# A change to a kernel

A Trainium2 kernel in raw Bass. Each change is traced through the code before it is run; then its result is given, and at the end why.

## The inputs

From the reference program:

~~~python
D_MODEL = 2048
BATCH = 1
SEQ = 256
DEPTH = 1
CHUNK = 64
PLE_DIM = 256
DN_HEADS = 16
DN_HEAD_DIM = 128
DN_WIDTH = DN_HEADS * DN_HEAD_DIM
SHORT_CONV = 4
CONV_CH = D_MODEL
CONV_KERNEL = 31
N_BRANCHES = 2
EPS = 1e-6
IN_SIZES = (3 * DN_WIDTH,
            DN_WIDTH,
            DN_HEADS,
            DN_HEADS,
            2 * CONV_CH,
            CONV_CH,
            N_BRANCHES * D_MODEL)
IN_COLS = sum(IN_SIZES)
N_HEADS = 16
QK_NOPE_DIM = 128
ROPE_DIM = 64
V_HEAD_DIM = 128
Q_LORA_RANK = 512
KV_LORA_RANK = 512
MLA_WIDTH = N_HEADS * V_HEAD_DIM
CONV_WIDTH = D_MODEL
CONV_K = 3
ROPE_THETA = 10000.0
RMS_EPS = 1e-6
BLOCK_Q = 128
IN_SPLIT = [
    Q_LORA_RANK,
    KV_LORA_RANK,
    ROPE_DIM,
    MLA_WIDTH,
    CONV_WIDTH,
    CONV_WIDTH,
    CONV_WIDTH,
    CONV_WIDTH,
    D_MODEL,
    D_MODEL,
]
IN_TOTAL = sum(IN_SPLIT)
_drawn_inputs = setup_inputs
def setup_inputs(seed=0):
    out = dict(first_inputs(seed))
    for name, value in second_inputs(seed + 1).items():
        if name != "x":
            out[name + "_2"] = value
    return out
def setup_inputs(seed=0):
    import zlib
    import numpy as np
    out = dict(_drawn_inputs(seed))
    spreads = {}
    factors = {'b_gate': 8.0,
     'b_dw': 2.892,
     'ln_b': 6.536,
     'pre_norm_g_2': 2.822,
     'q_a_norm_g_2': 8.0,
     'kv_a_norm_g_2': 8.0,
     'post_norm_g_2': 5.432}
    for name, (base, spread) in spreads.items():
        noise = np.random.default_rng([zlib.crc32(name.encode()), seed]).standard_normal(out[name].shape)
        drawn = base * np.exp(spread * noise) if base else spread * noise
        out[name] = __import__('jax').numpy.asarray(drawn.astype(out[name].dtype))
    for name, factor in factors.items():
        out[name] = (out[name] * factor).astype(out[name].dtype)
    return out
~~~

## The kernel

This version passes the check below. Parts that the changes do not touch are left out, as marked.

~~~python
from contextlib import ExitStack
import concourse.bass as bass
from concourse import mybir
ALU = mybir.AluOpType
ACT = mybir.ActivationFunctionType
AX = mybir.AxisListType
F32 = mybir.dt.float32
F32R = mybir.dt.float32r
I32 = mybir.dt.int32
P = 128
TOK = 256
TT = TOK // P
# ... lines 13 to 28 left out
SEQ_CHUNK = 64
# ... lines 30 to 33 left out
NCH = TOK // SEQ_CHUNK
SCAN = 2 * (NCH - 1)
CHUNK_ROWS = [slice(c * SEQ_CHUNK, (c + 1) * SEQ_CHUNK) for c in range(TOK // 2 // SEQ_CHUNK)]
# ... lines 37 to 141 left out
        self.eng, self.sem, self.n = eng, sem, 0
# ... lines 143 to 145 left out
    def wait(self, lag=0):
# ... lines 147 to 160 left out
def build_layer(nc, t, out):
# ... lines 162 to 164 left out
    def sem(name):
        if name not in sems:
            sems[name] = ctx.enter_context(nc.semaphore(name))
        return sems[name]
# ... lines 169 to 186 left out
    with ctx:
# ... lines 188 to 192 left out
        lvl = sb("lvl", [P, LEVELS, SEQ_CHUNK])
        m1u = sb("m1u", [P, SEQ_CHUNK])
        tri_c, ident_c = sb("tri_c", [P, SEQ_CHUNK]), sb("ident_c", [P, SEQ_CHUNK])
# ... lines 196 to 253 left out
        with ExitStack() as st:
# ... lines 255 to 271 left out
            decT, xs, bf, uinv, tinv = [s1(n, [P, TT, GH, SEQ_CHUNK]) for n in ("decT", "xs", "bf", "uinv", "tinv")]
            qkT = s1("qkT", [P, TT, GH, SEQ_CHUNK])
            state = s1("state", [P, GH, DK])
            oh, ol = s1("oh", [P, GH, TOK], F32R), s1("ol", [P, GH, TOK], F32R)
            gm, us, wT, otok, osq = xs, qd, kbT, qT, kT
# ... lines 277 to 324 left out
        X = ctx.enter_context(nc.psum_tensor("aux", [P, 4, NB], F32))
# ... lines 326 to 328 left out
        def used(ph, hl, i=0):
# ... lines 330 to 334 left out
        def _(sp):
# ... lines 336 to 345 left out
            def load_block(ph, bl, w, col, i=0, cl=None):
                cl = 4 * bl if cl is None else cl
                for c in range(KT // CHUNK_KT):
                    load(ph, cl + c, w[:, CHUNK_KT * c:CHUNK_KT * (c + 1), bass.ds(col, NB)], i)
# ... lines 350 to 396 left out
            with sp.Fori(0, NJ) as i:
# ... lines 398 to 402 left out
                for n, col in enumerate((C2_CG, C2_CIN, C2_ZC, C2_BG)):
                    load_block(ph, None, w_in2, i * NB + col, i, cl=4 + 4 * n)
# ... lines 405 to 419 left out
        def _(pool):
# ... lines 421 to 444 left out
            for m in (same, tri_incl, strict_lo):
                c.link(g.memset(m[:], 1.0))
                v = m[:].rearrange("p (b s) -> p b s", s=SEQ_CHUNK)
                c.link(g.affine_select(out=v, in_=v, compare_op=ALU.is_ge, fill=0.0, base=0,
                                       pattern=[[-SEQ_CHUNK, P // SEQ_CHUNK], [0, SEQ_CHUNK]], channel_multiplier=1))
                c.link(g.affine_select(out=v, in_=v, compare_op=ALU.is_ge, fill=0.0, base=SEQ_CHUNK - 1,
                                       pattern=[[SEQ_CHUNK, P // SEQ_CHUNK], [0, SEQ_CHUNK]], channel_multiplier=-1))
# ... lines 452 to 456 left out
            for n in range(2):
                c.link(g.memset(half_ones[n * SEQ_CHUNK:(n + 1) * SEQ_CHUNK, n, :], 1.0))
# ... lines 459 to 473 left out
            for rows_ in CHUNK_ROWS:
                c.inc(g.tensor_copy(lvl[rows_], lvl_wide[rows_, :, rows_]))
                c.inc(g.tensor_copy(m1u[rows_], m1u_wide[rows_, rows_]))
                c.inc(g.tensor_copy(tri_c[rows_], tri_incl[rows_, rows_]))
# ... lines 478 to 529 left out
            def delta_out(d):
                pool.wait_ge(sem("oT_lo"), 2 * (d + 1))
# ... lines 532 to 636 left out
        def _(act):
# ... lines 638 to 648 left out
            def sig(ins, name, value):
                ins.then_inc(sem(name), 1)
                act.wait_ge(sem(name), value)
# ... lines 652 to 838 left out
            def delta(hl, dv):
# ... lines 840 to 862 left out
                if hl == 16:
                    bank_copies(us, (0, 1), "uw_done", dv, "uw_ready", 4)
                    for n, r in enumerate(CHUNK_ROWS):
                        act.wait_ge(sem("uw_done"), dv(4, TT + n + 1))
                        sig(nc.scalar.copy(wT[:, :, :, r].rearrange("p t h i -> p (t h) i"), X[:, 2 + n].rearrange("p (m i) -> p m i", i=SEQ_CHUNK)),
# ... lines 868 to 888 left out
                if hl == 30:
                    act.wait_ge(sem("oT_tr"), dv(1, 1))
                    for q in range(2):
                        sig(A(oh[:, 2 * q:2 * q + 2], X[:, q].rearrange("p (a b) -> p a b", a=2), ACT.Copy, scale=pc2[:, R2_DN:R2_DN + 1]),
                            "oT_hi", dv(2, q + 1))
# ... lines 894 to 1153 left out
        def _(dve):
            c = Chain(dve, sem("dve_order"))
            V = nc.vector
            TC2 = TT * GH
            def sig(ins, name, value):
                ins.then_inc(sem(name), 1)
                dve.wait_ge(sem(name), value)
# ... lines 1161 to 1169 left out
            def over(ap, n):
                return ap.unsqueeze(2).to_broadcast([P, ap.shape[1], n])
            def rep(ap, n):
                return ap.unsqueeze(1).to_broadcast([P, n, ap.shape[1]])
            th = lambda tile: tile[:].rearrange("p t h d -> p (t h) d")
            col = lambda k: dcol[:, k].rearrange("p t h -> p (t h)")
            flat = lambda tile: tile[:].rearrange("p a b -> p (a b)")
            banks = lambda b: X[:, b:b + 2].rearrange("p b (h d) -> p (b h) d", h=GH)
            chunks = lambda b: X[:, b].rearrange("p (m d) -> p m d", d=SEQ_CHUNK)
# ... lines 1179 to 1248 left out
            def decays_in():
# ... lines 1250 to 1254 left out
                c.link(V.tensor_tensor(a_in, ba[:, :, HEADS:2 * HEADS], rep(ba_const[:, 1, :], TT), ALU.add))
# ... lines 1256 to 1259 left out
            def decays_log():
# ... lines 1261 to 1264 left out
                c.link(V.scalar_tensor_tensor(glog[:], ba_tmp[:, 5], -1.0, rep(ba_const[:, 0, :], TT), ALU.mult, ALU.mult))
# ... lines 1266 to 1322 left out
                    if hl == 4:
                        dve.wait_ge(sem("upad_ready"), i + 1)
                    if hl == 8:
                        gate_bias(0, ph, 0, i, i + 1)
                    if hl == 16:
                        gate_bias(1, ph, 1, i, i + 1)
                    conv_steps(steps, hl, 4, 31)
                c.wait()
                dve.sem_inc(sem("conv_done"), 1)
                glu(ph, 3, i, freed(ph, 2, i), i + 1)
                c.restart()
            ph = PH["GT3"]
            LAST = NJ - 1
            steps = [(k, a, LAST) for k in range(1, TAPS) for a in range(CT)]
            tap.apart = CT
            for hl in range(ph.hn):
                ahead(ph, hl)
                if hl == 0:
                    c.link(V.tensor_copy(pcw[:], pc[:, LAST * CT:, 0:TAPS + 1]))
                    rope_angles()
                if hl == 3:
                    rope_cosines()
                if hl == 4:
                    dve.wait_ge(sem("upad_ready"), NJ)
                if hl == 8:
                    gate_bias(0, ph, 0, 0, NJ)
                conv_steps(steps, hl, 4, 44)
            gate_bias(1, ph, 1, 0, NJ)
            ph = PH["ZB"]
            def z_gate(j):
                dve.wait_ge(sem("tanh_ready"), TANH_ZB + j + 1)
                gated(lambda x: sz0[:, x], lambda x: th0[:, x], j % 2, used(PH["ZB"], 8 * j + 7), freed(PH["ZB"], j))
            q4 = lambda tile, q: tile[:, CT * q:CT * (q + 1)]
            row4 = rep(rows[:], CT)
            def ln_centered(q):
                dve.wait_ge(sem("rows_ready"), 2)
                V.tensor_tensor(q4(y, q), q4(y, q), row4, ALU.subtract).then_inc(sem("ln_centered"), 1)
            def ln_norm(q):
                dve.wait_ge(sem("rows_ready"), 3)
                dve.wait_ge(sem("ln_centered"), NJ)
                V.tensor_tensor(q4(y, q), q4(y, q), row4, ALU.mult).then_inc(sem("ln_norm"), 1)
            for hl in range(ph.hn):
                ahead(ph, hl)
                if at_block(hl, 1) is not None:
                    z_gate(at_block(hl, 1))
                conv_steps(steps, 16 + hl, 4, 44)
                if 16 + hl == 44:
                    c.wait()
                    dve.sem_inc(sem("conv_done"), 1)
                if hl == LN_MEAN + 2:
                    ln_centered(0)
            c.restart()
            ph = PH["QKVZ"]
            def own(ph, hl, i, tap0=0):
                if hl == 0:
                    for n in range(3):
                        c.link(V.tensor_copy(wq4[:, n], pc[:, bass.ds(i * GH, GH), R_SC + n:N_ROWS:3]))
                    if tap0:
                        dve.sem_inc(sem("once_ready"), 1)
                for n, (_, _, _, (conv, conv_end), silu, back) in enumerate(OWN):
                    if hl == conv:
                        dve.wait_ge(sem("cpad_ready"), i * 3 + (n + 1))
                        if tap0:
                            dve.wait_ge(sem("tap0_ready"), n + 1)
                    if conv <= hl <= conv_end:
                        steps, m = [(k, h) for k in range(tap0, SHORT) for h in range(GH)], conv_end - conv + 1
                        for k, h in steps[len(steps) * (hl - conv) // m:len(steps) * (hl - conv + 1) // m]:
                            c.wait(GH - 1)
                            win, w = cpad[:, h, k:k + TOK], wq4[:, n, h, k:k + 1]
                            if k == 0:
                                c.inc(V.tensor_scalar(cy[:, h], win, w, None, ALU.mult))
                            else:
                                c.inc(V.scalar_tensor_tensor(cy[:, h], win, w, cy[:, h], ALU.mult, ALU.add))
                    if hl == conv_end:
                        c.wait()
                        dve.sem_inc(sem("conv4_done"), 1)
                    if hl == silu and n < 2:
                        dve.wait_ge(sem("cth_ready"), i * 3 + (n + 1))
                        sig(V.scalar_tensor_tensor(flat(cth), flat(cth), 1.0, flat(cy), ALU.add, ALU.mult), "s_ready", i * 2 + (n + 1))
                    if hl == back + 2 and n < 2:
# ... lines 1403 to 1418 stand in the diff
                if hl == 8:
                    c.inc(V.tensor_tensor(th(kbe), th(ktok), over(col(4), DK), ALU.mult))
                if hl == 10:
                    sig(V.tensor_tensor(th(ke), th(ktok), over(col(5), DK), ALU.mult), "k_scaled", dv(1, 1))
                    c.wait()
                if hl == 1:
                    dve.wait_ge(sem("kbT_tr"), dv(1, 1))
                    sig(V.tensor_copy(th(kbT), banks(2)), "kbT_ready", dv(1, 1))
                if hl == 3:
                    dve.wait_ge(sem("B_done"), dv(1, 1))
                    dve.wait_ge(sem("decT_ready"), dv(1, 1))
                    sig(V.tensor_tensor(th(bf), chunks(2), th(decT), ALU.mult), "bf_ready", dv(1, 1))
                    c.inc(V.tensor_tensor(th(decT), th(decT), rep(tri_c[:], TC2), ALU.mult))
                    c.link(V.tensor_tensor(th(xs), th(bf), rep(m1u[:], TC2), ALU.mult))
                    sig(V.tensor_tensor(th(uinv), rep(ident_c[:], TC2), th(xs), ALU.subtract), "uinv_ready", dv(1, 1))
                if hl == 4:
                    dve.wait_ge(sem("qdT_tr"), dv(1, 1))
                    sig(V.tensor_copy(th(qdT), banks(2)), "qdT_ready", dv(1, 1))
                if hl == 5:
                    dve.wait_ge(sem("qk_done"), dv(1, 1))
                    sig(V.tensor_tensor(th(qkT), chunks(0), th(decT), ALU.mult), "qkT_ready", dv(1, 1))
                def v_silu(x):
                    dve.wait_ge(sem("cth_ready"), dv(3, 3))
                    at = slice(x * P, (x + 1) * P)
                    v = flat(cth).rearrange("p (h n) -> p h n", h=GH)[:, :, at]
                    sig(V.scalar_tensor_tensor(v, v, 1.0, cy[:, :, at], ALU.add, ALU.mult), "v_ready", dv(2, x + 1))
                for l in range(LEVELS):
                    if hl == 6 + 2 * l:
                        dve.wait_ge(sem("lx_done"), dv(LEVELS, l + 1))
                        sig(V.tensor_tensor(th(xs), chunks(0), rep(lvl[:, l, :], TC2), ALU.mult), "xs_ready", dv(LEVELS, l + 1))
                    if hl == 7 + 2 * l:
                        dve.wait_ge(sem("ly_done"), dv(LEVELS, l + 1))
                        s = 4 << l
                        late = lambda ap: ap.rearrange("p m (b s) -> p (m b) s", s=s)[:, :, s // 2:]
                        early = lambda ap: ap.rearrange("p m (b s) -> p (m b) s", s=s)[:, :, 0:s // 2]
                        ins = V.tensor_tensor(late(th(uinv)), late(th(uinv)), late(chunks(0)), ALU.subtract)
                        if l < LEVELS - 1:
                            c.inc(ins)
                            ins = V.tensor_tensor(early(th(tinv)), early(th(tinv)), early(chunks(2)), ALU.subtract)
                        sig(ins, "inv_ready", dv(LEVELS, l + 1))
                        c.wait()
                if hl in (6, 7):
                    v_silu(hl - 6)
                for n in range(NCH):
                    x, (rows, out_rows) = n // 2, scan_rows(n)
                    if hl == 17 + 2 * n and n:
                        dve.wait_ge(sem("scan_done"), dv(SCAN, 2 * n))
                        for h in (0, GH // 2):
                            v = us[rows, x, h:h + GH // 2].rearrange("p h d -> p (h d)")
                            ins = V.tensor_tensor(v, v, X[out_rows[h], 0, h * DK:(h + GH // 2) * DK], ALU.subtract)
                            if h == 0:
                                c.inc(ins)
                        sig(ins, "scan_ready", dv(SCAN, 2 * n))
                        c.wait()
                    if hl == 18 + 2 * n and n < NCH - 1:
                        dve.wait_ge(sem("scan_done"), dv(SCAN, 2 * n + 1))
                        if n == 0:
                            sig(V.tensor_copy(state[:].rearrange("p h d -> p (h d)"), X[:, 0]), "scan_ready", dv(SCAN, 1))
                        else:
                            for h in range(GH):
                                ins = V.scalar_tensor_tensor(state[:, h], state[:, h], degl[:, x, n % 2, h:h + 1],
                                                             X[:, 0, h * DK:(h + 1) * DK], ALU.mult, ALU.add)
                                if h < GH - 1:
                                    c.inc(ins)
                            sig(ins, "scan_ready", dv(SCAN, 2 * n + 1))
                            c.wait()
                if hl == 25:
                    dve.wait_ge(sem("o_sq"), dv(2, 1))
                    sig(V.tensor_reduce(col(11), th(osq), AX.X, ALU.add), "o_square", dv(1, 1))
                if hl == 28:
                    dve.wait_ge(sem("o_sq"), dv(2, 2))
                    sig(V.tensor_tensor(th(otok), th(otok), th(sz), ALU.mult), "o_gated", dv(1, 1))
                if hl == 31:
                    for q in range(2):
                        dve.wait_ge(sem("oT_hi"), dv(2, q + 1))
                        sig(V.scalar_tensor_tensor(ol[:, 2 * q:2 * q + 2], X[:, q].rearrange("p (a b) -> p a b", a=2), pc2[:, R2_DN:R2_DN + 1],
                                                   oh[:, 2 * q:2 * q + 2].bitcast(F32), ALU.mult, ALU.subtract), "oT_lo", dv(2, q + 1))
            dve.wait_ge(sem("gate_out"), 32 * NJ)
            dve.wait_ge(sem("mask_ready"), MASK_LVL)
            c.link(V.memset(cpad[:, :, 0:SHORT - 1], 0.0))
# ... lines 1499 to 1574 left out
            def mix_gain(j):
                js = slice(j * NB, (j + 1) * NB)
                dve.wait_ge(acc_free[j % 2], freed(PH["MIX"], j))
                c.link(V.tensor_tensor(mix[:, :, js], mix[:, :, js], rep(gpost[:, js], TT), ALU.mult))
# ... lines 1579 to 1621 left out
            def ple_gain(j):
                js = slice(j * NB, (j + 1) * NB)
                c.link(V.tensor_tensor(gained(j), e[:, :, js], rep(gple[:, js], TT), ALU.mult))
# ... lines 1625 to 1709 left out
            for i in range(ph.iters):
                for hl in range(ph.hn):
# ... lines 1712 to 1722 left out
                    if hl == 5:
                        dve.wait_ge(acc_free[1], freed(ph, 1, i))
                        for x in range(TT):
                            q = qst[:, x].rearrange("p (h d) -> p h d", h=GH)
                            rope(q[:, :, NOPE:NOPE + ROPE // 2], q[:, :, NOPE + ROPE // 2:], qr[:, x], rep(cos_t[:, x], GH), rep(sin_t[:, x], GH),
# ... lines 1728 to 1732 left out
                    if hl == 12:
                        dve.wait_ge(sem("sc_done"), i + 1)
                        c.link(V.tensor_tensor(sc[:], X[:, 0:GH, 0:SCORES], rep(amask[:], GH), ALU.add))
# ... lines 1736 to 1743 left out
                    if hl == 19:
                        dve.wait_ge(sem("pv_done"), i + 1)
                        dve.wait_ge(sem("ost_free"), i + 1)
                        sig(V.tensor_tensor(th(ost), banks(0), over(rec[:].rearrange("p t h -> p (t h)"), VD), ALU.mult), "ost_ready", i + 1)
# ... lines 1748 to 1813 left out
            def out_gain(j):
                js = slice(j * NB, (j + 1) * NB)
                dve.wait_ge(acc_free[j % 2], freed(PH["OUT"], j))
                c.link(V.tensor_tensor(outst[:, :, js], outst[:, :, js], rep(gpost2[:, js], TT), ALU.mult))
# ... lines 1818 to 1836 left out
        def _(pe):
# ... lines 1838 to 1911 left out
                channels_first(cols(u), 0).then_inc(sem("uT_tr"), 1)
            x_transposed(0)
            x_transposed(1)
            ph = PH["GLU0"]
            for hl in range(ph.hn):
                pe.wait_ge(sem("op_lo"), 2 * OP_HT + hl + 1)
                model_half(ph, hl, 0, r1)
                if hl + 2 < KT // 2:
                    x_transposed(hl + 2)
            narrow(PH["BA"], r1, 2 * HEADS, 3)
            ph = PH["GLU1"]
            for hl in range(ph.hn):
                model_half(ph, hl, 0, r1)
                if hl == 0:
                    pe.wait_ge(sem("prep_ready"), PREP_NARROW)
                    narrow_tr(narrow_t, 2 * HEADS, 3).then_inc(sem("rows_tr"), 1)
                if hl == 1:
                    rows_transposed()
                if hl == 4:
                    log_decays()
            ph = PH["GLU"]
            with pe.Fori(0, ph.iters) as i:
                for hl in range(ph.hn):
                    model_half(ph, hl, i, r1)
                    if hl == 2:
                        u_transposed(ph, i)
            ph = PH["GT3"]
            for hl in range(ph.hn):
                model_half(ph, hl, 0, r1)
                if hl == 2:
                    u_transposed(ph, 0)
            ph = PH["ZB"]
            def part_sums(tile, kt):
                r = CHUNK_ROWS[kt % 2]
                return T.matmul(X[r, 0, 0:TOK], ones_mean[:, 0:SEQ_CHUNK], tile, start=kt < 2, stop=kt >= KT - 2)
            def z_transposed(j):
                pe.wait_ge(acc_free[j % 2], freed(PH["ZB"], j))
                channels_first(cols(sz0), 2).then_inc(sem("zT_tr"), 1)
            for hl in range(ph.hn):
                model_half(ph, hl, 0, r1)
                if at_block(hl, 2) is not None:
                    z_transposed(at_block(hl, 2))
                if hl == LN_MEAN:
                    pe.wait_ge(sem("conv_done"), NJ + 1)
                    for kt in range(KT):
                        ins = part_sums(y[:, kt], kt)
                    ins.then_inc(sem("small_done"), 1)
                if hl == LN_MEAN + 1:
                    pe.wait_ge(sem("rows_ready"), 1)
                    T.matmul(X[:, 1, 0:TOK], ones_mean[:], rows[:], start=True, stop=True).then_inc(sem("small_done"), 1)
            ph = PH["QKVZ"]
            def own(ph, hl, i):
                for n, (_, to_channels, _, _, _, back) in enumerate(OWN):
                    if hl == to_channels:
                        pe.wait_ge(acc_free[n % 2], freed(ph, n, i))
                        if n == 1:
                            pe.wait_ge(sem("tok_ready"), i * 2 + 1)
                        channels_first(cols(praw), OWN_BANKS[n]).then_inc(sem("ch_tr"), 1)
                    if hl == back and n < 2:
                        pe.wait_ge(sem("s_ready"), i * 2 + (n + 1))
                        pf = cth[:].rearrange("p a b -> p (a b)")
                        for x in range(TT):
                            for h in range(GH):
                                ins = T.transpose(X[:, 2 + x, h * DK:(h + 1) * DK], pf[:, h * TOK + x * P:h * TOK + (x + 1) * P], ident[:])
                        ins.then_inc(sem("tok_tr"), 1)
            PAIRS = [(x, h) for x in range(TT) for h in range(GH)]
            def per_chunk(bank, lhsT, rhs):
                for m, (x, h) in enumerate(PAIRS):
                    for r in CHUNK_ROWS:
                        ins = T.matmul(X[r, bank, m * SEQ_CHUNK:(m + 1) * SEQ_CHUNK], lhsT(x, h, r), rhs(x, h, r), start=True, stop=True)
                return ins
            def rows_of(tile):
                return lambda x, h, r: tile[r, x, h]
            def columns_of(tile):
                return lambda x, h, r: tile[:, x, h, r]
            def per_head_tr(bank, src, name=None):
                for x, h in PAIRS:
                    ins = T.transpose(X[:, bank + x, h * P:(h + 1) * P], src[:, x, h], ident[:])
                    if name is not None and h == GH - 1:
                        ins.then_inc(sem(name), 1)
                return ins
            def delta(hl, dv, i=None):
                if hl == 0:
                    pe.wait_ge(sem("ktok_ready"), dv(1, 1))
                    per_head_tr(0, ktok, "kT_tr")
                    pe.wait_ge(sem("kb_ready"), dv(1, 1))
                    per_head_tr(2, kb).then_inc(sem("kbT_tr"), 1)
                if hl == 1:
                    pe.wait_ge(sem("kT_ready"), dv(2, 2))
                    pe.wait_ge(sem("gm_ready"), dv(1, 1))
                    T.matmul(X[:, 0], strict_lo[:], gm[:].rearrange("p t h i -> p (t h i)"), start=True, stop=True).then_inc(sem("decay_done"), 1)
                if hl == 2:
                    pe.wait_ge(sem("kbT_ready"), dv(1, 1))
                    per_chunk(2, columns_of(kT), columns_of(kbT)).then_inc(sem("B_done"), 1)
                if hl == 3:
                    pe.wait_ge(sem("decT_ready"), dv(1, 1))
                    pe.wait_ge(sem("q_scaled"), dv(1, 1))
                    per_head_tr(0, qtok, "qT_tr")
                    pe.wait_ge(sem("bf_ready"), dv(1, 1))
                    per_head_tr(2, qd).then_inc(sem("qdT_tr"), 1)
                if hl == 4:
                    pe.wait_ge(sem("qT_ready"), dv(2, 2))
                    per_chunk(0, columns_of(kT), columns_of(qT)).then_inc(sem("qk_done"), 1)
                    pe.wait_ge(sem("uinv_ready"), dv(1, 1))
                    pe.wait_ge(sem("qdT_ready"), dv(1, 1))
                    per_chunk(2, rows_of(uinv), lambda x, h, r: ident[r, r]).then_inc(sem("tinv_tr"), 1)
                for l in range(LEVELS):
                    if hl == 5 + 2 * l:
                        if l == 0:
                            pe.wait_ge(sem("qkT_ready"), dv(1, 1))
                            pe.wait_ge(sem("tinv_ready"), dv(1, 1))
                        else:
                            pe.wait_ge(sem("inv_ready"), dv(LEVELS, l))
                        per_chunk(0, rows_of(bf), rows_of(tinv)).then_inc(sem("lx_done"), 1)
                    if hl == 6 + 2 * l:
                        pe.wait_ge(sem("xs_ready"), dv(LEVELS, l + 1))
                        ins = per_chunk(0, rows_of(xs), rows_of(uinv))
                        if l < LEVELS - 1:
                            if hl == 10 and i is not None:
                                pe.wait_ge(sem("cpad_ready"), i * 3 + 1)
                            ins = per_chunk(2, rows_of(uinv), rows_of(xs))
                        ins.then_inc(sem("ly_done"), 1)
                if hl in (7, 9):
                    x = (hl - 7) // 2
                    pe.wait_ge(sem("v_ready"), dv(2, x + 1))
                    if x:
                        pe.wait_ge(sem("vb_ready"), dv(2, x))
                    for h in range(GH):
                        at = h * TOK + x * P
                        ins = T.transpose(X[:, 1, h * DK:(h + 1) * DK], cth[:].rearrange("p a b -> p (a b)")[:, at:at + P], ident[:])
                    ins.then_inc(sem("v_tr"), 1)
                if hl == 15:
                    pe.wait_ge(sem("vb_ready"), dv(2, 2))
                    pe.wait_ge(sem("inv_ready"), dv(LEVELS, LEVELS))
                    pe.wait_ge(sem("k_scaled"), dv(1, 1))
                    for x, h in PAIRS:
                        for r in CHUNK_ROWS:
                            ins = T.matmul(X[r, x, h * P:(h + 1) * P], uinv[r, x, h], vb[r, x, h], start=True, stop=True)
                        if h == GH - 1:
                            ins.then_inc(sem("uw_done"), 1)
                    for m, (x, h) in enumerate(PAIRS):
                        for n, r in enumerate(CHUNK_ROWS):
                            ins = T.matmul(X[:, 2 + n, m * SEQ_CHUNK:(m + 1) * SEQ_CHUNK], kbe[r, x, h], uinv[r, x, h], start=True, stop=True)
                            if (x, h) == PAIRS[-1]:
                                ins.then_inc(sem("uw_done"), 1)
                for n in range(NCH):
                    x, (rows, out_rows) = n // 2, scan_rows(n)
                    hs = [slice(h * DK, (h + 1) * DK) for h in range(GH)]
                    if hl == 16 + 2 * n and n:
                        pe.wait_ge(sem("scan_ready"), dv(SCAN, 2 * n - 1))
                        for h in TURNS:
                            ins = T.matmul(X[out_rows[h], 0, hs[h]], wT[:, x, h, rows], state[:, h], start=True, stop=True)
                        ins.then_inc(sem("scan_done"), 1)
                    if hl == 17 + 2 * n:
                        if n == 0:
                            pe.wait_ge(sem("uw_ready"), dv(4, 4))
                        else:
                            pe.wait_ge(sem("scan_ready"), dv(SCAN, 2 * n))
                            pe.wait_ge(sem("o_ready"), dv(NCH, n))
                            for h in TURNS:
                                T.matmul(X[out_rows[h], 1, hs[h]], qdT[:, x, h, rows], state[:, h], start=h % (GH // 2) == 0, stop=False)
                        for h in TURNS:
                            ins = T.matmul(X[out_rows[h], 1, hs[h]], qkT[rows, x, h], us[rows, x, h],
                                           start=n == 0 and h % (GH // 2) == 0, stop=(h + 1) % (GH // 2) == 0)
                        ins.then_inc(sem("o_done"), 1)
                        if n < NCH - 1:
# ... lines 2078 to 2082 left out
                    channels_first(lambda x, a: otok[:, x, a], 0).then_inc(sem("oT_tr"), 1)
# ... lines 2084 to 2321 left out
~~~

## The check

Each version is built for the chip and then run in the instruction-level simulator with its race detector on. The run must end, and the outputs must be finite and agree with the reference within bounds. A version can fail by a data race, a semaphore race, a deadlock, NaN or inf, wrong values, a read of memory that it has not written, or a refusal by the build. The simulator fills memory that was never written with NaN and refuses most reads of bytes that still belong to an earlier tile. The race detector takes semaphore waits and drains, with what follows from them, as order. Queue order serves between TensorE's matmuls and transposes, except in the row-tile case below; on another engine it does not order a compute instruction's write after an earlier compute instruction's read, whatever the distance. It also counts as data races, when nothing orders them, two engines on one PSUM bank and 32-partition quadrant, reads included; two matmuls from different row tiles of one tiling mode into one bank and quadrant; and two Pool instructions in which different Q7 cores both read or both write the same 16 partitions, the cores being counted from each operand's start partition. A wait on an engine's compute instruction covers its earlier compute instructions. Most reads of SBUF or PSUM bytes last written under another tensor's name are refused, padding included.

## Change 1, to the kernel above

~~~diff
--- before.py
+++ after.py
@@ -1403,16 +1403,15 @@
                         dve.wait_ge(sem("qk_sq"), i * 2 + (n + 1))
                         sig(V.tensor_reduce(col(8 + n), cy[:].rearrange("p a n -> p (a n)").rearrange("p (m d) -> p m d", d=DK), AX.X, ALU.add),
                             "qk_square", i * 2 + (n + 1))
-                if hl == 31:
+                if hl == 30:
                     dve.wait_ge(sem("cols_ready"), i + 1)
                     sig(V.tensor_tensor(th(ktok), th(ktok), over(col(2), DK), ALU.mult), "ktok_ready", i + 1)
                     sig(V.tensor_tensor(th(kb), th(ktok), over(col(3), DK), ALU.mult), "kb_ready", i + 1)
+                    sig(V.tensor_tensor(th(gm), rep(tri_c[:], TC2), over(col(7), SEQ_CHUNK), ALU.mult), "gm_ready", i + 1)
             def z_silu(ph, i):
                 dve.wait_ge(sem("tanh_ready"), i + (TANH_Z + 1))
                 gated(lambda x: sz[:, x].rearrange("p h d -> p (h d)"), lambda x: sz[:, x].rearrange("p h d -> p (h d)"), 1, used(ph, 31, i), freed(ph, 3, i))
             def delta(hl, dv):
-                if hl == 0:
-                    sig(V.tensor_tensor(th(gm), rep(tri_c[:], TC2), over(col(7), SEQ_CHUNK), ALU.mult), "gm_ready", dv(1, 1))
                 if hl == 2:
                     c.link(V.tensor_tensor(th(qtok), th(qtok), over(col(0), DK), ALU.mult))
                     sig(V.tensor_tensor(th(qd), th(qtok), over(col(1), DK), ALU.mult), "q_scaled", dv(1, 1))
~~~

### Trace

1. The diff has three parts.
 - Part a: in the QKVZ `own`, the block waiting on `cols_ready` moves from `hl == 31` to `hl == 30`. It covers `ktok`, `kb`, `col(2)`, `col(3)`, `ktok_ready` and `kb_ready`.
 - Part b: the same block gains the `gm` product, which reads `tri_c` and `col(7)`, writes `gm` (an alias of `xs`) and increments `gm_ready` with value `i + 1`.
 - Part c: `delta` loses its `hl == 0` block, the former writer of `gm`. The removed block held no `wait_ge` except the one inside `sig`.

2. Counts. The old value was `dv(1, 1)`, and `ktok_ready` uses `i + 1` in `own` while PE waits for `dv(1, 1)`. The two agree for head group d = i, so `gm_ready` takes 1, 2, 3 and so on in both versions. PE waits `gm_ready >= dv(1, 1)` at delta hl 1. For group 0 that wait needs 1, which is now given at own hl 30 of trip 0. A middle group d needs d + 1 from trip d, and the last group gets its value from the last own trip. There is still one increment per group.

3. Overlap of groups. PE's `if hl == 10 and i is not None: pe.wait_ge(sem("cpad_ready"), i * 3 + 1)` indicates that the delta of group i-1 runs beside `own` of trip i. The new writes of trip i at hl 30 must therefore not hit anything that delta i-1 still reads.

4. Does the early `gm` write overwrite a live `xs`? In delta i-1, `xs` is written at hl 3 and at hl 6 + 2l, and PE reads it at hl 6 + 2l. The slice `s = 4 << l` in 64-wide chunks gives five levels if the last one spans a chunk, so the last read is at hl 14. DVE itself waits `ly_done` to `dv(LEVELS, l + 1)` at hl 7 + 2l, which is 15 for l = 4. PE's `ly_done` increment stands on the last matmul, and the Trainium skill's tensor-engine page states that matmuls complete in program order. By hl 30 DVE has observed every read of `xs`. Later delta steps use `us` (`qd`), `wT` (`kbT`), `otok` (`qT`) and `osq` (`kT`), none of them `xs`. This closes on the printed lines.

5. Does anything overwrite `gm` before PE reads it at delta hl 1 of group i? The next DVE write to `xs` is at delta hl 3, after the wait on `B_done`. PE issues B at hl 2, after the `decay_done` matmul, so the old reader is covered. DVE at hl 31 of delta i-1 writes `ol` only.

6. Does the early `ktok` and `kb` write meet a reader of delta i-1? PE transposes `ktok` and `kb` at hl 0, and DVE waited for `kbT_tr` at hl 1; that increment follows all those transposes. DVE reads `ktok` at hl 8 and 10, and `c.wait()` follows. These reads are long observed by hl 30.

7. Operands of the new product. `rep(tri_c[:], TC2)` is [128, 8, 64], `over(col(7), SEQ_CHUNK)` is [128, 8, 64] and `th(gm)` is the same. The instruction is verbatim the old one, all in SBUF. `tri_c` comes from Pool, and DVE waits `mask_ready` for `MASK_LVL` in the code after `delta`.

8. Is `col(7)` ready at hl 30? Its writer is left out. The old read at delta hl 0 had no wait of its own, nor do the reads of `col(0)`, `col(1)`, `col(4)` and `col(5)`, so one earlier signal seems to cover the set. `cols_ready` at `i + 1` is the candidate. Another wait, such as `tanh_ready` in `z_silu`, stood between the two places and could have covered it instead. The printed lines cannot settle this.

9. Can the earlier `cols_ready` wait block? Its producer needs `qk_square`, given at `back + 2`, which stands above the moved block in `own`. The squares are reduced from `cy`, and conv n = 2 reuses `cy` before `own` ends, so `back + 2` for n = 1 comes before conv n = 2. A cycle would need the producer to wait for something DVE does at hl 31, such as `oT_lo` in `delta_out` on Pool, or an `ahead` step. Producer and call order are left out. No printed line shows such a cycle.

10. Same-engine neighbours: each of the three products ends in `sig`, which waits on its own semaphore. `kb` reads the scaled `ktok` after that wait, and `gm` reads neither.

11. Weighing: the riskiest new access is the `gm` write over `xs`, closed by the wait on `ly_done` at hl 15. What remains is the unseen source of `col(7)` and the unseen producer of `cols_ready`; neither gives a shown fault. The forecast is a pass.

Verdict before the run: it passes the check (chance of passing: 77 in 100).

### Result

The version failed with a data race.

~~~text
PsumBankConflict: PSUM bank conflict (core 0): PE WRITE(aux) and the earlier Activation READ(aux) both use PSUM bank 4, partitions 0-31, and nothing orders them: the earlier instruction is Activation instruction #449 and engine PE is only synchronized with Activation instructions through #448.
Prior Instruction I-2660 : ACT Activation wait:S[oT_tr]>=R[Activation_Activation___fori_2334_i_snap_2337] out=[dt.float32r@oh_set:[[1024, 128], [1, 512]]] in=[dt.float32@aux_set:[[2048, 128], [1, 512]], 0, dt.float32@pc2_set+8:[[9, 128], [1, 1]], 0] func=ActivationFunctionType.Copy  update:S[oT_hi]++1
Current Instruction I-11371 :  PE Matmult wait:S[ktok_ready]>=2 out=[dt.float32@aux_set:[[2048, 128], [1, 128]]] in=[dt.float32@ident_set:[[128, 128], [1, 128]], dt.float32@ktok_set:[[1024, 128], [1, 128]]] start_tensor_calc=True stop_tensor_calc=True is_transpose=True tile_size=(128, 128) tile_position=(0, 0) 
~~~

## Trying a fix

The message sets a PE transpose of `ktok` into PSUM bank 4, gated by `ktok_ready` at 2, against the earlier Activation read #449 of that bank. That read is the first `oh` copy of delta `hl == 30`, from `X[:, 0]`. DVE waits for both copies' `oT_hi` only at delta `hl == 31`. With `ktok_ready` at `hl == 31`, likely after that step, its increment carried this order to PE. Moving it to `hl == 30` puts it before those waits, so PE is ordered only through #448. DVE's own `ol` reads of `X[:, q]` lose their cover too. PE therefore needs the previous group's final `oT_lo`, counted `dv(2, 0)`, before either per-head transpose. It follows both engines' reads of both banks and leaves all three products early.

~~~diff
--- before.py
+++ after.py
@@ -1992,4 +1992,5 @@
             def delta(hl, dv, i=None):
                 if hl == 0:
+                    pe.wait_ge(sem("oT_lo"), dv(2, 0))
                     pe.wait_ge(sem("ktok_ready"), dv(1, 1))
                     per_head_tr(0, ktok, "kT_tr")
~~~

Each group adds two to `oT_lo`, so group d waits for 2d, and group 0 waits for zero. The second increment follows DVE's `oT_hi` waits and both `ol` products, closing the reads of banks 0 and 1 of `aux`. PE has issued the needed `oT_tr` before this wait, so no cycle shows. Risks are the left-out definition of `dv` at zero and some other order that the late `ktok_ready` supplied. These are smaller than the evidence for the cure. Chance of passing: 83 in 100.

The patched version passed the check.

The run confirms that the one wait is enough in the simulator; the patched version was not run on a chip. It cures the fault: PE's first transposes come after the last reads of both banks, and the three products stay at `hl == 30`. Given up is any start of those transposes before the previous group's `hl == 31` reads. The placing of `ktok_ready` and the value of `dv(2, 0)` rested on left-out lines.

## Why change 1 failed

The deciding rule is the check's: two engines on one PSUM bank and 32-partition quadrant need an order, reads included. Before the change the late `ktok_ready` supplied it, likely because DVE's delta ran before `own` at hl 31.

A chip would be harmed if the accesses overlap: the Trainium skill's PSUM page reports `PSUM_COLLISION` and wrong read data. An early transpose would also destroy values not yet read.

The trace in hindsight. Step 5 is right about writes but left out a read: "DVE at hl 31 of delta i-1 writes `ol` only." That instruction also reads `X[:, q]`, after `dve.wait_ge(sem("oT_hi"), dv(2, q + 1))`. Steps 4 to 6 tested only the SBUF buffers `gm`, `ktok` and `kb`. No step asked which PSUM banks PE writes once `ktok_ready` lets it go.

Step 2 matched the counts rightly, but counts do not show that the semaphore covers the same accesses at hl 30 as at hl 31. Step 9 even named `oT_lo` at hl 31, but only in search of a cycle. Step 11 named the wrong access as the riskiest: it was not the `gm` write over `xs` but PE's earlier write of `X[:, 0]`, so more remained open than the two unseen sources it listed.

Step 8's doubt about `col(7)` came to nothing in the simulator: the patched version keeps that move and passes.

To carry over. When a signal moves earlier on its engine, list the waits it now precedes, and check whether the receiver relied on them for other memory, here the PSUM banks it overwrites, as well as for the data the signal names.
